# Respacing of the expert-choice (top-k) pieces within the vector engine's row loop for the later token blocks

A Trainium2 kernel in raw Bass, reviewed for correctness before it was run.

## The reference

~~~python
import math
import jax, jax.numpy as jnp
from jax import lax
import numpy as np
D_MODEL = 1024
BATCH = 1
SEQ = 1024
DEPTH = 1
MEM_LEN = 256
MLA_HEADS = 8
QK_NOPE_DIM = 64
QK_ROPE_DIM = 32
V_HEAD_DIM = 64
Q_LORA_RANK = 384
KV_LORA_RANK = 256
MLA_OUT = MLA_HEADS * V_HEAD_DIM
CONV_GROUPS = 8
CONV_DIM = 512
CONV_WIDTH = 3
GROUP_DIM = 64
MIX_WIDTH = MLA_OUT + CONV_DIM
IN_PROJ_COLS = Q_LORA_RANK + KV_LORA_RANK + QK_ROPE_DIM + 3 * CONV_DIM
ROPE_THETA = 10000.0
Q_BLOCK = 128
X_HEADS = 4
X_HEAD_DIM = D_MODEL // X_HEADS
PEER_HEADS = 8
PEER_KEYS = 128
PEER_EXPERTS = PEER_KEYS * PEER_KEYS
PEER_QDIM = 128
PEER_TOPK = 16
PEER_BLOCK = 128
EPS = 1e-6
kernel_name = 'hybrid_mla_shortconv_memxattn_peer'
def rmsnorm(t, g):
    tf = t.astype(jnp.float32)
    tf = tf * lax.rsqrt(jnp.mean(tf * tf, axis=-1, keepdims=True) + EPS)
    return (tf * g.astype(jnp.float32)).astype(t.dtype)
def rope_tables(positions, dim, dtype):
    inv = ROPE_THETA ** (-jnp.arange(0, dim, 2, dtype=jnp.float32) / dim)
    ang = positions.astype(jnp.float32)[..., None] * inv
    return jnp.cos(ang).astype(dtype), jnp.sin(ang).astype(dtype)
def apply_rope(t, cos, sin):
    half = t.shape[-1] // 2
    t1, t2 = t[..., :half], t[..., half:]
    return jnp.concatenate([t1 * cos - t2 * sin, t2 * cos + t1 * sin], axis=-1)
def mla_branch(c_q, c_kv, k_rope_raw, cos, sin, g_q, w_uq, g_kv, w_ukv):
    B, S, _ = c_q.shape
    q = (rmsnorm(c_q, g_q) @ w_uq).reshape(B, S, MLA_HEADS, QK_NOPE_DIM + QK_ROPE_DIM)
    q_nope = q[..., :QK_NOPE_DIM]
    q_rope = apply_rope(q[..., QK_NOPE_DIM:], cos[:, :, None, :], sin[:, :, None, :])
    kv = (rmsnorm(c_kv, g_kv) @ w_ukv).reshape(B, S, MLA_HEADS, QK_NOPE_DIM + V_HEAD_DIM)
    k_nope = kv[..., :QK_NOPE_DIM]
    v = kv[..., QK_NOPE_DIM:]
    k_rope = apply_rope(k_rope_raw, cos, sin)
    scale = 1.0 / math.sqrt(QK_NOPE_DIM + QK_ROPE_DIM)
    kpos = jnp.arange(S)
    def block(i):
        start = i * Q_BLOCK
        qn = lax.dynamic_slice_in_dim(q_nope, start, Q_BLOCK, axis=1)
        qr = lax.dynamic_slice_in_dim(q_rope, start, Q_BLOCK, axis=1)
        s = (jnp.einsum('bqhd,bkhd->bhqk', qn, k_nope)
             + jnp.einsum('bqhd,bkd->bhqk', qr, k_rope)).astype(jnp.float32) * scale
        qpos = start + jnp.arange(Q_BLOCK)
        mask = kpos[None, :] <= qpos[:, None]
        s = jnp.where(mask[None, None], s, -jnp.inf)
        p = jax.nn.softmax(s, axis=-1).astype(v.dtype)
        return jnp.einsum('bhqk,bkhd->bqhd', p, v)
    o = lax.map(block, jnp.arange(S // Q_BLOCK))
    return jnp.transpose(o, (1, 0, 2, 3, 4)).reshape(B, S, MLA_OUT)
def short_conv_branch(gate_b, gate_c, hx, conv_w):
    z = gate_c * hx
    zc = lax.conv_general_dilated(
        z, conv_w[:, None, :].astype(z.dtype), window_strides=(1,),
        padding=[(CONV_WIDTH - 1, 0)], dimension_numbers=('NWC', 'WIO', 'NWC'),
        feature_group_count=CONV_DIM)
    return gate_b * zc
def mixer_block(xn, cos, sin, w_in, g_q, w_uq, g_kv, w_ukv, conv_w, g_out, w_o):
    B, S, _ = xn.shape
    proj = xn @ w_in
    o1 = Q_LORA_RANK
    o2 = o1 + KV_LORA_RANK
    o3 = o2 + QK_ROPE_DIM
    o4 = o3 + CONV_DIM
    o5 = o4 + CONV_DIM
    y_mla = mla_branch(proj[..., :o1], proj[..., o1:o2], proj[..., o2:o3],
                       cos, sin, g_q, w_uq, g_kv, w_ukv)
    y_conv = short_conv_branch(proj[..., o3:o4], proj[..., o4:o5], proj[..., o5:], conv_w)
    y = jnp.concatenate([y_mla, y_conv], axis=-1).reshape(B, S, MIX_WIDTH // GROUP_DIM, GROUP_DIM)
    y = rmsnorm(y, g_out.reshape(MIX_WIDTH // GROUP_DIM, GROUP_DIM)).reshape(B, S, MIX_WIDTH)
    return y @ w_o
def memory_xattn(hn, memn, w_xq, w_xkv, w_xo):
    B, S, D = hn.shape
    M = memn.shape[1]
    q = (hn @ w_xq).reshape(B, S, X_HEADS, X_HEAD_DIM)
    kv = (memn @ w_xkv).reshape(B, M, 2, X_HEADS, X_HEAD_DIM)
    k, v = kv[:, :, 0], kv[:, :, 1]
    s = jnp.einsum('bshd,bmhd->bhsm', q, k).astype(jnp.float32) / math.sqrt(X_HEAD_DIM)
    p = jax.nn.softmax(s, axis=-1).astype(v.dtype)
    o = jnp.einsum('bhsm,bmhd->bshd', p, v).reshape(B, S, D)
    return o @ w_xo
def peer_ffn(hn, w_pq, sub_keys, u_experts, v_experts):
    B, S, D = hn.shape
    T = B * S
    xt = hn.reshape(T, D)
    q = (xt @ w_pq).reshape(T, PEER_HEADS, 2, PEER_QDIM // 2)
    s = jnp.einsum('thcd,hcnd->thcn', q, sub_keys).astype(jnp.float32)
    s_top, i_top = lax.top_k(s, PEER_TOPK)
    cand_s = (s_top[:, :, 0, :, None] + s_top[:, :, 1, None, :]).reshape(T, PEER_HEADS, PEER_TOPK * PEER_TOPK)
    cand_i = (i_top[:, :, 0, :, None] * PEER_KEYS + i_top[:, :, 1, None, :]).reshape(T, PEER_HEADS, PEER_TOPK * PEER_TOPK)
    best_s, best_pos = lax.top_k(cand_s, PEER_TOPK)
    experts = jnp.take_along_axis(cand_i, best_pos, axis=-1)
    gates = jax.nn.softmax(best_s, axis=-1).astype(hn.dtype)
    nb = T // PEER_BLOCK
    def block(args):
        xb, eb, gb = args
        u_sel = jnp.take(u_experts, eb, axis=0)
        a = jax.nn.gelu(jnp.einsum('td,thkd->thk', xb, u_sel)) * gb
        v_sel = jnp.take(v_experts, eb, axis=0)
        return jnp.einsum('thk,thkd->td', a, v_sel)
    out = lax.map(block, (xt.reshape(nb, PEER_BLOCK, D),
                          experts.reshape(nb, PEER_BLOCK, PEER_HEADS, PEER_TOPK),
                          gates.reshape(nb, PEER_BLOCK, PEER_HEADS, PEER_TOPK)))
    return out.reshape(B, S, D)
def setup_inputs(seed: int = 0) -> dict:
    key = jax.random.key(seed)
    ks = iter(jax.random.split(key, 32))
    f32 = jnp.float32
    def nrm(shape, scale):
        return jax.random.normal(next(ks), shape, f32) * scale
    def gain(shape):
        return 1.0 + 0.02 * jax.random.normal(next(ks), shape, f32)
    L = DEPTH
    x = jax.random.normal(next(ks), (BATCH, SEQ, D_MODEL), f32)
    mem = jax.random.normal(next(ks), (BATCH, MEM_LEN, D_MODEL), f32)
    offs = jax.random.randint(next(ks), (BATCH, 1), 0, 1024, dtype=jnp.int32)
    positions = offs + jnp.arange(SEQ, dtype=jnp.int32)[None, :]
    return {
        'x': x,
        'mem': mem,
        'positions': positions,
        'g_mix': gain((L, D_MODEL)),
        'w_in': nrm((L, D_MODEL, IN_PROJ_COLS), D_MODEL ** -0.5),
        'g_q': gain((L, Q_LORA_RANK)),
        'w_uq': nrm((L, Q_LORA_RANK, MLA_HEADS * (QK_NOPE_DIM + QK_ROPE_DIM)), Q_LORA_RANK ** -0.5),
        'g_kv': gain((L, KV_LORA_RANK)),
        'w_ukv': nrm((L, KV_LORA_RANK, MLA_HEADS * (QK_NOPE_DIM + V_HEAD_DIM)), KV_LORA_RANK ** -0.5),
        'conv_w': nrm((L, CONV_WIDTH, CONV_DIM), CONV_WIDTH ** -0.5),
        'g_out': gain((L, MIX_WIDTH)),
        'w_o': nrm((L, MIX_WIDTH, D_MODEL), MIX_WIDTH ** -0.5),
        'g_x': gain((L, D_MODEL)),
        'g_mem': gain((L, D_MODEL)),
        'w_xq': nrm((L, D_MODEL, D_MODEL), D_MODEL ** -0.5),
        'w_xkv': nrm((L, D_MODEL, 2 * D_MODEL), D_MODEL ** -0.5),
        'w_xo': nrm((L, D_MODEL, D_MODEL), D_MODEL ** -0.5),
        'g_ffn': gain((L, D_MODEL)),
        'w_pq': nrm((L, D_MODEL, PEER_HEADS * PEER_QDIM), D_MODEL ** -0.5),
        'sub_keys': nrm((L, PEER_HEADS, 2, PEER_KEYS, PEER_QDIM // 2), (PEER_QDIM // 2) ** -0.5),
        'u_experts': nrm((L, PEER_EXPERTS, D_MODEL), D_MODEL ** -0.5),
        'v_experts': nrm((L, PEER_EXPERTS, D_MODEL), PEER_HEADS ** -0.5),
        'g_final': gain((D_MODEL,)),
    }
def reference(x, mem, positions, g_mix, w_in, g_q, w_uq, g_kv, w_ukv, conv_w, g_out, w_o,
              g_x, g_mem, w_xq, w_xkv, w_xo, g_ffn, w_pq, sub_keys, u_experts, v_experts, g_final):
    cos, sin = rope_tables(positions, QK_ROPE_DIM, x.dtype)
    h = x
    for l in range(DEPTH):
        h = h + mixer_block(rmsnorm(h, g_mix[l]), cos, sin, w_in[l], g_q[l], w_uq[l],
                            g_kv[l], w_ukv[l], conv_w[l], g_out[l], w_o[l])
        h = h + memory_xattn(rmsnorm(h, g_x[l]), rmsnorm(mem, g_mem[l]),
                             w_xq[l], w_xkv[l], w_xo[l])
        h = h + peer_ffn(rmsnorm(h, g_ffn[l]), w_pq[l], sub_keys[l], u_experts[l], v_experts[l])
    return rmsnorm(h, g_final)
_drawn_inputs = setup_inputs
def setup_inputs(seed=0):
    import zlib
    import numpy as np
    out = dict(_drawn_inputs(seed))
    spreads = {}
    factors = {'g_q': 3.173, 'g_out': 2.716, 'g_x': 8.0, 'g_mem': 8.0, 'g_ffn': 22.886, 'g_final': 7.96}
    for name, (base, spread) in spreads.items():
        noise = np.random.default_rng([zlib.crc32(name.encode()), seed]).standard_normal(out[name].shape)
        drawn = base * np.exp(spread * noise) if base else spread * noise
        out[name] = __import__('jax').numpy.asarray(drawn.astype(out[name].dtype))
    for name, factor in factors.items():
        out[name] = (out[name] * factor).astype(out[name].dtype)
    return out
~~~

## The kernel before

This version passed the check below.

Parts that the change does not touch are left out, as marked.

~~~python
import math
from contextlib import ExitStack
import concourse.bass as bass
from concourse import mybir
F32 = mybir.dt.float32
BF16 = mybir.dt.bfloat16
U32 = mybir.dt.uint32
I32 = mybir.dt.int32
ALU = mybir.AluOpType
ACT = mybir.ActivationFunctionType
AX_X = mybir.AxisListType.X
P = 128
SEQ = 1024
D = 1024
KT = D // P
BLOCKS = SEQ // P
MEM = 256
HEADS = 8
NOPE, ROPE, VDIM = 64, 32, 64
HALF = ROPE // 2
QK = NOPE + ROPE
QRANK, KVRANK = 384, 256
QT, KVT = QRANK // P, KVRANK // P
LT = QT + KVT
CONV = 512
TAPS = 3
GROUPS, GDIM = 16, 64
XHEADS, XDIM = 4, 256
PHEADS, PKEYS, PDIM = 8, 128, 64
TOPK = 16
EXPERTS = PHEADS * TOPK
EPS = 1e-6
NEG = -1e30
LOWEST = -3e38
ROUNDER = 1.5 * 2 ** 23
TURN_PARTS = (6.28125, 0.0019350051879882812, 2 * math.pi - 6.28125 - 0.0019350051879882812)
PI_BELOW = 3.1415925
HALFC = 512
HB = 2
NG = BLOCKS // HB
GT = HB * P
HH = HB * HEADS
WRING = 4
HSLOTS = 3
WCHUNK = 2048
RING = 6
RECTS = [(0, 1, 16), (1, 1, 8), (2, 2, 5), (4, 4, 3), (8, 8, 1)]
CAND = sum(ni * nj for _, ni, nj in RECTS)
PAIRS = SEQ * TOPK * PHEADS // P // 2
BLOCK_PAIRS = EXPERTS // 2
RR = 8
OWN, ROWS_A_TURN = 3, 4
DIAGS = 4
HHALF = PHEADS // 2
LEAD = 16
PARTS = [(0, 0, 1), (0, 1, 1), (0, 2, 2), (0, 4, 4)] + [(b, hd, HHALF) for b in range(1, BLOCKS) for hd in (0, HHALF)]
PART_AT = {(b * EXPERTS + hd * TOPK) // 2: n for n, (b, hd, _) in enumerate(PARTS)}
PARTS_BEFORE = [sum(first < b for first, *_ in PARTS) for b in range(BLOCKS + 1)]
ROOM = {"x": 3, "xT": 1, "c": 3, "kr": 1, "gc": 3, "hx": 3, "gb": 3, "q": 1, "kv": 1, "qT": 1, "head": 1, "oT": 1,
        "wo": 3, "hT": 2, "xq": 2, "xs": 1, "pT": 2, "ox": 1, "cb": 2, "nT": 2, "pq": 3, "ps": 1}
FEWER = {"x": 3, "gc": 1, "hx": 1, "gb": 1, "wo": 1, "kr": 1, "hT": 1, "pT": 1, "oT": 1, "ps": 1}
FIRST_UNITS = 13
ROOMS = [dict((stage, 0) for stage in ROOM)] + [dict((stage, n - (FEWER.get(stage, 0) if g == 1 else 0)) for stage, n in ROOM.items()) for g in range(1, NG)]
STAGES = [("x", 1), ("xT", 2 * HB), ("c", 3), ("kr", 1), ("gc", 2), ("hx", 2), ("gb", 2), ("q", 2 * HB), ("kv", 2 * HB),
# ... lines 65 to 67 left out
HALVED = ("head", "wo", "pT", "cb", "nT", "pq", "ps")
# ... lines 69 to 77 left out
HALVED_PAIRS = halved_pairs()
# ... lines 79 to 85 left out
KEEP_AT = 8
assert all(units_before_keys(g) > (2 * g - 2) * BLOCK_PAIRS + (KEEP_AT if g > 1 else 2 * KEEP_AT) for g in range(1, NG))
ROWS = SEQ * EXPERTS // P
OWNED = [n % ROWS_A_TURN < OWN and not (n // 2 in HALVED_PAIRS and n % 2) for n in range(ROWS)]
OWN_BEFORE = [sum(OWNED[:n]) for n in range(ROWS + 1)]
ADDED_BEFORE = [n - OWN_BEFORE[n] for n in range(ROWS + 1)]
POOL_CONSTS = 23
LATENTS = [(0, 2), (2, 1), (3, 2)]
G_MIX, G_Q, G_KV, G_OUT, G_X, G_MEM = 0, KT, KT + QT, KT + QT + KVT, 2 * KT + QT + KVT, 3 * KT + QT + KVT
G_COLS = 4 * KT + QT + KVT
# ... lines 96 to 109 left out
C_CQ, C_CKVR, C_CONV, C_UQ, C_UKV, C_HEAD, C_O, C_XQ, C_XK, C_XV, C_XO, C_PQ, C_KEYS = 0, 2, 4, 10, 12, 13, 16, 20, 24, 25, 26, 30, 32
CHUNKS = 35
HRING = 4
KEY_PARTS = 2
KEY_CHUNKS = 2 * KEY_PARTS
LATE_XW, LATE_WO, LATE_XQ = 4, 20, 22
LATE_STEPS = [4] * LATE_XW + [1] * (LATE_WO - LATE_XW)
LATE_ENDS = [sum(LATE_STEPS[:f + 1]) for f in range(LATE_WO)]
LATE_AT_TURN = [1, 1, 1, 1, 2, 1, 2, 1, 2, 1, 2, 1] + [2, 2, 2, 1, 1, 1, 1, 0]
# ... lines 119 to 170 left out
JOBS = bank_jobs()
JOB = {(part, stage, i): n for n, (part, stage, i, _) in enumerate(JOBS)}
EMPTIER = [who for *_, who in JOBS]
COUNT = [EMPTIER[:n + 1].count(who) for n, who in enumerate(EMPTIER)]
# ... lines 175 to 196 left out
CHUNK_LAST = chunk_last_jobs()
# ... lines 198 to 204 left out
CHUNK_IN = chunk_arrivals()
# ... lines 206 to 215 left out
TURNS = turn_counts()
KB = 1024
FIRST_BYTE = 16512
LAST_BYTE = 229344
def layer_kernel(nc, w, out):
    ctx = ExitStack()
    with ctx:
# ... lines 223 to 226 left out
        def sem(name):
            return ctx.enter_context(nc.semaphore(name))
        def dram(name, shape):
            return nc.dram_tensor(name, shape, F32, kind="Internal").ap()
        w = dict(w, xk=dram("xk_d", [1, P, WCHUNK]), xv=dram("xv_d", [1, P, WCHUNK]))
        keys_d = dram("keys_d", [HEADS, QK, SEQ])
        vals_d = dram("vals_d", [HEADS, P, BLOCKS, VDIM])
        where = [0.0]
        def own(name, shape, dt=F32):
# ... lines 236 to 242 left out
        gcol = own("gcol", [P, G_COLS])
        cos_t = own("cos_t", [P, BLOCKS, HALF])
        sin_t = own("sin_t", [P, BLOCKS, HALF])
        convw = own("convw", [P, TAPS, 4])
        ones = own("ones", [P, 2])
# ... lines 248 to 305 left out
        T = own("T", [P, KT, GT])
# ... lines 307 to 334 left out
        memx = at("memx", s0 + 8, [P, 2, D])
        ang = at("ang", r0 + 32, [P, 4, BLOCKS, HALF])
        xqs = at("xqs", r0, [P, 4, WCHUNK])
        values_0 = at("values_0", r0 + 32, [P, 3, WCHUNK])
# ... lines 339 to 341 left out
        xo_2b = at("xo_2b", s0 + 24, [P, D])
        posf = at("posf", r0 + 36, [P, BLOCKS])
        invf = at("invf", r0 + 37, [P, HALF])
        posi = at("posi", r0 + 38, [P, BLOCKS], I32)
        ps = ctx.enter_context(nc.psum_tensor("ps", [P, 8, HALFC], F32))
        acc = ps[:, 6:8, :].rearrange("p a c -> p (a c)")
# ... lines 348 to 461 left out
        def _(sp):
# ... lines 463 to 577 left out
            for s in range(2):
                sp.wait_ge(out_stored[s], 16 * (BLOCKS // 2))
        @block.gpsimd
        def _(pool):
# ... lines 582 to 604 left out
            assert done[0] == POOL_CONSTS, done[0]
            for n in range(BLOCKS * EXPERTS):
                b, k = n // EXPERTS, n % EXPERTS
                if n % 2 == 0 and n // 2 in PART_AT:
# ... lines 609 to 625 left out
        def _(act):
# ... lines 627 to 636 left out
            def row_work():
                for p in range(PAIRS + 5):
                    b, at_pair = p // BLOCK_PAIRS, p % BLOCK_PAIRS
                    if at_pair == ((KEEP_AT if b else 2 * KEEP_AT) if (b + 1) % HB else BLOCK_PAIRS - 8) and b + 1 < BLOCKS:
                        keep_h(b + 1)
                    if at_pair == 2 and b:
                        act.wait_ge(sums_out, b)
                        act.drain()
                        act.activation(hn_junk[(b - 1) % 3][:], acc_v[:, (b - 1) % 2, :], ACT.Square, accum_out=fss[:, (b - 1) % 2:(b - 1) % 2 + 1])
                        act.drain()
                        root(fstd[:, (b - 1) % 2:(b - 1) % 2 + 1], fss[:, (b - 1) % 2:(b - 1) % 2 + 1], D).then_inc(froot_set, 1)
                    if at_pair == 4 and b:
                        act.wait_ge(out_set, b)
                        act.dma_start(out[(b - 1) * P:b * P, :], acc_v[:, (b - 1) % 2, :]).then_inc(out_stored[(b - 1) % 2], 16)
                    if p < PAIRS:
                        for r in range(2):
                            n, k = 2 * p + r, 2 * at_pair + r
                            act.wait_ge(dot_set, n + 1)
                            act.activation(gelu[:, p % 4, r:r + 1], dots[:, p % 4, r:r + 1], ACT.Gelu_apprx_tanh)
# ... lines 656 to 1345 left out
                    for j in range(2):
                        block_cross_values(1, j)
                    take(work, 2)
                    for i in (1, 3):
                        cross_out(i, 2)
                    take(work, 1)
                    for i in range(2, 4):
                        turn_normed(i)
                    block_queries(1, spaced(work, 2, 32))
                    scores(1, 0)
                    for i in range(2, 4):
                        queries(i, 2)
                    for b in range(HB):
                        scores(b, 1)
                    return
                take(work, ROOMS[g]["hT"] - 1)
                for i in range(2 * HB):
                    turn_stream(i)
                take(work, 1)
                emptied(pe, g, "hT", 2 * HB - 1)
                for i in range(2 * HB):
                    cross_queries(i)
                for i in range(2 * HB):
                    take(work, ROOMS[g]["xs"])
                    cross_scores(i)
                take(work, ROOMS[g]["pT"])
                for i in range(2 * HB):
                    turn_cross(i)
                for i in range(2 * HB):
                    take(work, ROOMS[g]["ox"])
                    cross_values(i)
                for i in range(2 * HB):
                    cross_out(i, ROOMS[g]["cb"])
                take(work, ROOMS[g]["nT"])
                for i in range(2 * HB):
                    turn_normed(i)
                emptied(pe, g, "nT", 2 * HB - 1)
                for j in range(2):
                    for i in (2 * j, 2 * j + 1):
                        queries(i, ROOMS[g]["pq"])
                    for b in range(HB):
                        take(work, ROOMS[g]["ps"])
                        scores(b, j)
            pe.wait_ge(pool_set, POOL_CONSTS)
            for i in range(4):
                pe.wait_ge(scaled_set, i // 2 + 1)
                turn("m", "mT", i, lambda k: mems[:, i // 2, (4 * (i % 2) + k) * P:(4 * (i % 2) + k + 1) * P])
            emptied(pe, "m", "mT", 3)
            memory_keys()
            late = late_work()
            work = row_work()
            front(0, work)
            for g in range(1, NG):
                front(g, work)
            rest_of(work)
        @block.vector
        def _(dve):
            def topk(part):
                b, first_hd, heads = PARTS[part]
                emptied(dve, b // HB, "ps", b % HB * 4 + 2 * (first_hd // HHALF) + 1)
                psc = scores_s[:, b % HB]
                steps_t, picks_t = steps[b % HB][:, first_hd:first_hd + heads], picks[b % HB][:, first_hd:first_hd + heads]
                sets = [(c, hd) for c in range(2) for hd in range(heads)]
                for first in range(0, len(sets), 4):
                    some = sets[first:first + 4]
                    def scores(c, hd):
                        return psc[:, c * PHEADS + first_hd + hd, :]
                    for c, hd in some:
                        dve.max(best_v[:, c * heads + hd, 0:8], scores(c, hd))
                    dve.drain()
                    yield
                    for c, hd in some:
                        n = c * heads + hd
                        dve.max_index(best_i[:, n, 0:8], best_v[:, n, 0:8], scores(c, hd))
                        dve.match_replace(scores(c, hd), best_v[:, n, 0:8], scores(c, hd), LOWEST)
                    dve.drain()
                    yield
                    for c, hd in some:
                        dve.max(best_v[:, c * heads + hd, 8:16], scores(c, hd))
                    dve.drain()
                    for c, hd in some:
                        n = c * heads + hd
                        dve.max_index(best_i[:, n, 8:16], best_v[:, n, 8:16], scores(c, hd))
                    yield
                dve.drain()
                both = 2 * heads
                dve.tensor_copy(best_f[:, 0:both], best_i[:, 0:both])
                v4 = best_v[:, 0:both].rearrange("p (c h) k -> p h c k", h=heads)
                first = 0
                for i0, ni, nj in RECTS:
                    a = v4[:, :, 0, i0:i0 + ni].unsqueeze(3).to_broadcast([P, heads, ni, nj])
                    c = v4[:, :, 1, 0:nj].unsqueeze(2).to_broadcast([P, heads, ni, nj])
                    d = cand_v[:, 0:heads, first:first + ni * nj].rearrange("p h (i j) -> p h i j", i=ni)
                    dve.tensor_tensor(d, a, c, ALU.add)
                    first += ni * nj
                dve.drain()
                dve.tensor_copy(hops[:, 0:both, 0:1], best_f[:, 0:both, 0:1])
                dve.tensor_tensor(hops[:, 0:both, 1:], best_f[:, 0:both, 1:], best_f[:, 0:both, 0:TOPK - 1], ALU.subtract)
                yield
                for hd in range(heads):
                    dve.max(top_v[:, hd, 0:8], cand_v[:, hd, :])
                dve.drain()
                for hd in range(heads):
                    dve.max_index(top_p[:, hd, 0:8], top_v[:, hd, 0:8], cand_v[:, hd, :])
                    dve.match_replace(cand_r[:, hd, :], top_v[:, hd, 0:8], cand_v[:, hd, :], LOWEST)
                dve.drain()
                yield
                for hd in range(heads):
                    dve.max(top_v[:, hd, 8:16], cand_r[:, hd, :])
                dve.drain()
                for hd in range(heads):
                    dve.max_index(top_p[:, hd, 8:16], top_v[:, hd, 8:16], cand_r[:, hd, :])
                dve.tensor_tensor(part_gates(part).rearrange("p (h k) -> p h k", h=heads), top_v[:, 0:heads],
                                  top_v[:, 0:heads, 0:1].to_broadcast([P, heads, TOPK]), ALU.subtract).then_inc(gate_in, 1)
                dve.drain()
                yield
                wide = [P, heads, TOPK, TOPK]
                dve.tensor_copy(pos_h[:, 0:heads], top_p[:, 0:heads])
                dve.drain()
                dve.tensor_tensor(steps_t, pos_h[:, 0:heads].unsqueeze(3).to_broadcast(wide),
                                  starts[:].unsqueeze(1).unsqueeze(1).to_broadcast(wide), ALU.is_ge)
                dve.drain()
                dve.tensor_tensor(picks_t, steps_t, start_steps[:].unsqueeze(1).unsqueeze(1).to_broadcast(wide), ALU.mult)
                dve.drain()
                dve.tensor_reduce(start_f[:, 0:heads], picks_t, AX_X, ALU.add)
                dve.drain()
                yield
                dve.tensor_tensor(off_h[:, 0:heads], pos_h[:, 0:heads], start_f[:, 0:heads], ALU.subtract)
                dve.tensor_tensor(picks_t, steps_t, hops[:, 0:heads].unsqueeze(2).to_broadcast(wide), ALU.mult)
                dve.drain()
                dve.tensor_reduce(sel_f[:, 0, 0:heads * TOPK].rearrange("p (h k) -> p h k", h=heads), picks_t, AX_X, ALU.add)
                dve.tensor_tensor(steps_t, off_h[:, 0:heads].unsqueeze(3).to_broadcast(wide),
                                  ranks[:].unsqueeze(1).unsqueeze(1).to_broadcast(wide), ALU.is_ge)
                dve.drain()
                yield
                dve.tensor_tensor(picks_t, steps_t, hops[:, heads:both].unsqueeze(2).to_broadcast(wide), ALU.mult)
                dve.drain()
                dve.tensor_reduce(sel_f[:, 1, 0:heads * TOPK].rearrange("p (h k) -> p h k", h=heads), picks_t, AX_X, ALU.add)
                dve.drain()
                some = slice(0, heads * TOPK)
                dve.scalar_tensor_tensor(out=sel_f[:, 0, some], in0=sel_f[:, 0, some], scalar=float(PKEYS), in1=sel_f[:, 1, some],
                                         op0=ALU.mult, op1=ALU.add)
                dve.drain()
                dve.tensor_copy(idx[:, b % 2, first_hd * TOPK:(first_hd + heads) * TOPK], sel_f[:, 0, some]).then_inc(idx_set, 1)
                dve.drain()
                yield
            def normalise_gates(part):
                heads = PARTS[part][2]
                g3 = part_gates(part).rearrange("p (h k) -> p h k", h=heads)
                dve.wait_ge(gate_exp, part + 1)
                dve.tensor_reduce(gsum[:, 0:heads], g3, AX_X, ALU.add)
                dve.drain()
                dve.reciprocal(grin[:, 0:heads], gsum[:, 0:heads])
                dve.drain()
                dve.tensor_tensor(g3, g3, grin[:, 0:heads].unsqueeze(2).to_broadcast([P, heads, TOPK]), ALU.mult).then_inc(gate_set, 1)
            def add_sums(b):
                dve.wait_ge(mm_set, OWN_BEFORE[(b + 1) * EXPERTS])
                dve.wait_ge(ax_set, ADDED_BEFORE[(b + 1) * EXPERTS])
                dve.tensor_tensor(acc_v[:, b % 2, :], acc_v[:, b % 2, :], acc, ALU.add).then_inc(sums_out, 1)
            def finish(b):
                col = b % 2
                dve.wait_ge(froot_set, b + 1)
                dve.reciprocal(frin[:, col:col + 1], fstd[:, col:col + 1])
                dve.drain()
                if b == 0:
                    dve.wait_ge(fin_in, 16)
                dve.scalar_tensor_tensor(out=acc_v[:, col, :], in0=acc_v[:, col, :], scalar=frin[:, col:col + 1], in1=g_fin[:],
                                         op0=ALU.mult, op1=ALU.mult).then_inc(out_set, 1)
            def product(n):
                b, k = n // EXPERTS, n % EXPERTS
                dve.wait_ge(rows_in[n % RR], 16 * (n // RR + 1))
                dve.tensor_tensor_reduce(out=rows[n % RR][:, 0:D], in0=rows[n % RR][:, 0:D], in1=hn[:, b % 3, :], scale=1.0,
                                         scalar=0.0, op0=ALU.mult, op1=ALU.add,
                                         accum_out=dots[:, n // 2 % 4, n % 2:n % 2 + 1]).then_inc(dot_set, 1)
            def add_row(n):
                b = n // EXPERTS
                if ADDED_BEFORE[n] == ADDED_BEFORE[b * EXPERTS]:
                    dve.wait_ge(h_set, b + 1)
                dve.wait_ge(av_set, n + 1)
                if ADDED_BEFORE[n]:
                    dve.wait_ge(ax_set, ADDED_BEFORE[n])
                dve.scalar_tensor_tensor(out=acc_v[:, b % 2, :], in0=rows[n % RR][:, D:2 * D],
                                         scalar=weight[:, n // 2 % 4, n % 2:n % 2 + 1], in1=acc_v[:, b % 2, :],
                                         op0=ALU.mult, op1=ALU.add).then_inc(ax_set, 1)
            def choices():
                for part in range(len(PARTS)):
                    yield from topk(part)
                    yield "part"
            chosen = choices()
            parts_done = [0]
            def piece(upto):
                if parts_done[0] < upto and next(chosen, None) == "part":
                    parts_done[0] += 1
            def row_work():
                for p in range(PAIRS + 5):
                    b, at_pair = p // BLOCK_PAIRS, p % BLOCK_PAIRS
                    if p < 30:
                        piece(3 if p < FIRST_UNITS + 1 else 4)
                    elif at_pair < 28 and at_pair % 2:
                        piece(PARTS_BEFORE[b] + 2)
                    if b + 1 < BLOCKS and (b + 1) % HB and (28 <= at_pair < 42 if b < HB else 48 <= at_pair < 62):
                        piece(PARTS_BEFORE[b + 1] + 1)
                    if b + 1 < BLOCKS and (b + 1) % HB == 0 and at_pair >= BLOCK_PAIRS - LEAD:
                        piece(PARTS_BEFORE[b + 1] + 1)
                    if p + 2 in PART_AT:
                        assert parts_done[0] > PART_AT[p + 2]
                    if p >= BLOCK_PAIRS and at_pair == 1:
                        add_sums(b - 1)
                    if p >= BLOCK_PAIRS and at_pair == 3:
                        finish(b - 1)
                    if p < PAIRS:
                        product(2 * p)
                        if p in PART_AT:
                            normalise_gates(PART_AT[p])
                        product(2 * p + 1)
                    if 1 <= p <= PAIRS and not OWNED[2 * p - 1]:
                        add_row(2 * p - 1)
                    yield
            def gains(first, tiles):
                return gcol[:, first:first + tiles].unsqueeze(2).to_broadcast([P, tiles, P])
            def scale_x(g):
                dve.wait_ge(root_set, roots(g, 1))
                dve.reciprocal(rinv[:, 0:HB], std[:, 0:HB])
                dve.drain()
                for b in range(HB):
                    dve.tensor_scalar((xn if g else xs)[:, b, :], (xs if g else h)[:, b, :], rinv[:, b:b + 1], None, ALU.mult).then_inc(scaled_set, 1)
            def turned_x(g, i):
                b, q = i // 2, i % 2
                filled(dve, g, "xT", i)
                dve.tensor_tensor(T[:, 4 * q:4 * q + 4, tokens(b)], bank(g, "xT", i).rearrange("p (k t) -> p k t", k=4),
                                  gains(G_MIX + 4 * q, 4), ALU.mult).then_inc(dve_out, 1)
            def memory_keys():
                for part in range(KEY_PARTS):
                    if part == 1:
                        for i in range(2 * HB):
                            turned_x(0, i)
                    filled(dve, "m", "kv", 2 * part + 1)
                    dve.tensor_copy(xkT[:, 4 * part + 2:4 * part + 4, :], bank("m", "kv", 2 * part + 1).rearrange("p (k m) -> p k m", k=2))\
                        .then_inc(dve_out, 1)
            def late_out(f):
                dve.wait_ge(late_set, f + 1)
                if f < LATE_XW:
                    dve.tensor_copy(xv[:, f % 2, half_cols(f // 2)], late_bank(f)).then_inc(late_dve, 1)
                elif f < LATE_WO:
                    dve.tensor_copy(late_xw(f), late_bank(f)).then_inc(late_dve, 1)
                else:
                    dve.tensor_tensor(h[:, 1, half_cols(f - LATE_WO)], h[:, 1, half_cols(f - LATE_WO)], late_bank(f), ALU.add)\
                        .then_inc(late_dve, 1)
            def add_to_h(g, stage, i):
                half, b = i // HB, i % HB
                filled(dve, g, stage, i)
                if g and stage == "wo" and i == 0:
                    dve.wait_ge(stream_set, g)
                dve.tensor_tensor(h[:, b, half_cols(half)], h[:, b, half_cols(half)], bank(g, stage, i), ALU.add)\
                    .then_inc(dve_out, 1)
            def front(g, work):
                if g:
                    first = min(2, ROOMS[g]["x"])
                    take(work, first)
                    if g > 1:
                        scale_x(g)
                    take(work, ROOMS[g]["x"] - first)
                    for i in range(2 * HB):
                        take(work, ROOMS[g]["xT"])
                        turned_x(g, i)
                take(work, 3 * ROOMS[g]["c"])
                take(work, ROOMS[g]["kr"])
                take(work, 2 * ROOMS[g]["gc"])
                emptied(dve, g, "ss", 0)
                dve.reciprocal(rinv[:, 4:4 + 2 * HB], std[:, 4:4 + 2 * HB]).then_inc(latr_set, 1)
                dve.tensor_copy(z[:, :, 0:2], zt[:])
                for i in range(2):
                    take(work, ROOMS[g]["hx"])
                    filled(dve, g, "hx", i)
                    emptied(dve, g, "gc", i)
                    dve.tensor_tensor(z[:, 2 * i:2 * i + 2, 2:], gcb[:, 2 * i:2 * i + 2, :],
                                      bank(g, "hx", i).rearrange("p (m t) -> p m t", m=2), ALU.mult).then_inc(dve_out, 1)
                dve.drain()
                if g == 0:
                    dve.wait_ge(taps_in, 16 * 3)
                for m in range(4):
                    dve.tensor_scalar(T2[:, 4 + m, :], z[:, m, 0:GT], convw[:, 0, m:m + 1], None, ALU.mult)
                dve.drain()
                for k in (1, 2):
                    for m in range(4):
                        dve.scalar_tensor_tensor(out=T2[:, 4 + m, :], in0=z[:, m, k:k + GT], scalar=convw[:, k, m:m + 1],
                                                 in1=T2[:, 4 + m, :], op0=ALU.mult, op1=ALU.add)
                    dve.drain()
                dve.tensor_copy(zt[:], z[:, :, GT:])
                dve.drain()
                for i in range(2):
                    take(work, ROOMS[g]["gb"])
                    filled(dve, g, "gb", i)
                    dve.tensor_tensor(T2[:, 4 + 2 * i:6 + 2 * i, :], T2[:, 4 + 2 * i:6 + 2 * i, :],
                                      bank(g, "gb", i).rearrange("p (m t) -> p m t", m=2), ALU.mult).then_inc(dve_out, 1)
                def turned_pairs(b):
                    tile = qk[b % 2]
                    emptied(dve, g, "kr", 0)
                    dve.tensor_copy(tile[:, HEADS:, NOPE:], krs[:, b, :].unsqueeze(1).to_broadcast([P, HEADS, ROPE]))
                    emptied(dve, g, "kv", 2 * b + 1)
                    dve.drain()
                    t1, t2 = tile[:, :, NOPE:NOPE + HALF], tile[:, :, NOPE + HALF:]
                    cos = cos_t[:, g * HB + b, :].unsqueeze(1).to_broadcast([P, 2 * HEADS, HALF])
                    sin = sin_t[:, g * HB + b, :].unsqueeze(1).to_broadcast([P, 2 * HEADS, HALF])
                    dve.tensor_tensor(rtmp[:, 0], t1, sin, ALU.mult)
                    dve.tensor_tensor(rtmp[:, 1], t2, sin, ALU.mult)
                    dve.drain()
                    dve.tensor_tensor(t1, t1, cos, ALU.mult)
                    dve.tensor_tensor(t2, t2, cos, ALU.mult)
                    dve.drain()
                    dve.tensor_tensor(t1, t1, rtmp[:, 1], ALU.subtract)
                    dve.tensor_tensor(t2, t2, rtmp[:, 0], ALU.add).then_inc(qk_set, 1)
                def group_roots(b):
                    emptied(dve, g, "gss", b)
                    two = gsq[:, 2 * b:2 * b + 2, :].rearrange("p m t -> p (m t)")
                    dve.reciprocal(two, two)
                    dve.drain()
                    for m in range(2 * b, 2 * b + 2):
                        dve.scalar_tensor_tensor(out=T2[:, 4 + m, :], in0=T2[:, 4 + m, :],
                                                 scalar=gcol[:, G_OUT + 4 + m:G_OUT + 5 + m], in1=gsq[:, m, :],
                                                 op0=ALU.mult, op1=ALU.mult).then_inc(yc_set, 1)
                for b in range(HB + 1):
                    if b < HB:
                        take(work, 2 * ROOMS[g]["q"] + 2 * ROOMS[g]["kv"])
                        if b:
                            group_roots(b - 1)
                        turned_pairs(b)
                    if b:
                        take(work, 2 * ROOMS[g]["qT"])
                group_roots(HB - 1)
                def biggest(i):
                    n = key_blocks(g, i) * P
                    dve.wait_ge(score_set, g * HH + i + 1)
                    dve.tensor_reduce(nmx[:, i % 4:i % 4 + 1], head_scores(i, n), AX_X, ALU.max, negate=True).then_inc(max_set, 1)
                for i in range(HH + 4):
                    take(work, ROOMS[g]["head"])
                    if i < HH:
                        biggest(i)
                    if g == 0:
                        for f in late_at(i):
                            if f % 2:
                                late_out(f)
                dve.wait_ge(o_out, 2 * g + 2)
                for b in range(HB):
                    dve.tensor_reduce(oss[:, b, :], osq[:, b, :].rearrange("p (h d) -> p h d", h=HEADS), AX_X, ALU.add)
                dve.tensor_tensor(ostd[:], rsum[:], rsum[:], ALU.mult)
                dve.drain()
                dve.scalar_tensor_tensor(out=ostd[:], in0=ostd[:], scalar=VDIM * EPS, in1=oss[:], op0=ALU.mult, op1=ALU.add)\
                    .then_inc(oss_set, 1)
                if g == 0:
                    late_out(LATE_WO - 5)
                first = min(1, HB * ROOMS[g]["oT"])
                take(work, first)
                dve.wait_ge(root_set, roots(g, 2))
                dve.reciprocal(orin[:], orin[:])
                dve.drain()
                for b in range(HB):
                    o3 = ot[:, b, :].rearrange("p (h d) -> p h d", h=HEADS)
                    dve.tensor_tensor(o3, o3, orin[:, b, :].unsqueeze(2).to_broadcast([P, HEADS, VDIM]), ALU.mult)\
                        .then_inc(ot_set, 1)
                if g == 0:
                    late_out(LATE_WO - 3)
                take(work, HB * ROOMS[g]["oT"] - first)
                for b in range(HB):
                    filled(dve, g, "oT", b)
                    dve.tensor_tensor(T2[:, 0:4, tokens(b)], bank(g, "oT", b).rearrange("p (k t) -> p k t", k=4),
                                      gains(G_OUT, 4), ALU.mult).then_inc(dve_out, 1)
                if g == 0:
                    late_out(LATE_WO - 1)
                def turned_h(i):
                    b, q = i // 2, i % 2
                    filled(dve, g, "hT", i)
                    if i == 0 and g + 1 < NG:
                        dve.wait_ge(vals_stored, 16 * (g + 1))
                    dve.tensor_tensor(T[:, 4 * q:4 * q + 4, tokens(b)], bank(g, "hT", i).rearrange("p (k t) -> p k t", k=4),
                                      gains(G_X + 4 * q, 4), ALU.mult).then_inc(dve_out, 1)
                def spread(b):
                    emptied(dve, g, "xs", HB + b)
                    dve.reciprocal(xrin[:, b, :], xsum[:, b, :])
                    dve.drain()
                    x4 = xprobs[:, b, :].rearrange("p (h m) -> p h m", h=XHEADS)
                    dve.tensor_tensor(x4, x4, xrin[:, b, :].unsqueeze(2).to_broadcast([P, XHEADS, MEM]), ALU.mult)\
                        .then_inc(xprob_set, 1)
                def cross_biggest(i):
                    half, b = i // HB, i % HB
                    filled(dve, g, "xs", i)
                    dve.tensor_reduce(xmx[:, b, 2 * half:2 * half + 2], bank(g, "xs", i).rearrange("p (h m) -> p h m", h=2),
                                      AX_X, ALU.max, negate=True)
                    dve.drain()
                    dve.tensor_scalar(xbias[:, b, 2 * half:2 * half + 2], xmx[:, b, 2 * half:2 * half + 2],
                                      rinv[:, 12 + b:13 + b], None, ALU.mult).then_inc(xmax_set, 1)
                def inverse(first, n, root_no):
                    dve.wait_ge(root_set, roots(g, root_no))
                    dve.reciprocal(rinv[:, first:first + n], std[:, first:first + n])
                    dve.drain()
                def normed(b):
                    dve.wait_ge(gffn_in, 16 * (g + 1))
                    dve.scalar_tensor_tensor(out=hn[:, (g * HB + b) % 3, :], in0=h[:, b, :], scalar=rinv[:, 16 + b:17 + b],
                                             in1=g_ffn[:], op0=ALU.mult, op1=ALU.mult).then_inc(hn_set, 1)
                if g == 0:
                    for i in (0, 2):
                        add_to_h(g, "wo", i)
                    for i in range(2):
# ... lines 1749 to 1819 left out
            a = [ang[:, k] for k in range(4)]
            dve.tensor_tensor(a[0], posf[:].unsqueeze(2).to_broadcast([P, BLOCKS, HALF]),
                              invf[:].unsqueeze(1).to_broadcast([P, BLOCKS, HALF]), ALU.mult)
            dve.drain()
            dve.tensor_scalar(a[1], a[0], 1.0 / (2 * math.pi), ROUNDER, ALU.mult, ALU.add)
# ... lines 1825 to 1855 left out
def kernel(**inputs):
# ... lines 1857 to 1864 left out
    arrays = {
        "x": one["x"], "mem": one["mem"],
        "pos": one["positions"].reshape(BLOCKS, P).T,
        "inv_freq": (np.float32(10000.0) ** (-np.arange(0, ROPE, 2, dtype=np.float32) / np.float32(ROPE)))[None],
        "gcol": np.concatenate([one[k].reshape(-1, P).T for k in ("g_mix", "g_q", "g_kv", "g_out", "g_x", "g_mem")], 1),
# ... lines 1870 to 1886 left out
    w = {k: nc.dram_tensor("in_" + k, a.shape, mybir.dt.from_np(a.dtype), kind="ExternalInput").ap() for k, a in arrays.items()}
    for name in ("cross_a", "cross_b"):
        w[name] = nc.dram_tensor(name, [4, P, WCHUNK], F32, kind="Internal").ap()
    out = nc.dram_tensor("out", [1, SEQ, D], F32, kind="ExternalOutput").ap()
# ... lines 1891 to 1893 left out
~~~

## The change

The vector engine interleaves PEER expert selection for the next block, cut into small pieces, with row products of the current block. For blocks from `HB` on, the pieces of the next block's first half used to run back to back late in the block. They are now issued on every second pair, starting at pair 32 or 34, so that selection work spreads evenly and row products are held up less. The first group keeps its old windows.

~~~diff
--- before.py
+++ after.py
@@ -1542,11 +1542,11 @@
                     if p < 30:
                         piece(3 if p < FIRST_UNITS + 1 else 4)
                     elif at_pair < 28 and at_pair % 2:
                         piece(PARTS_BEFORE[b] + 2)
-                    if b + 1 < BLOCKS and (b + 1) % HB and (28 <= at_pair < 42 if b < HB else 48 <= at_pair < 62):
+                    if b + 1 < BLOCKS and (b + 1) % HB and (28 <= at_pair < 42 if b < HB else at_pair in range(32, 60, 2)):
                         piece(PARTS_BEFORE[b + 1] + 1)
-                    if b + 1 < BLOCKS and (b + 1) % HB == 0 and at_pair >= BLOCK_PAIRS - LEAD:
+                    if b + 1 < BLOCKS and (b + 1) % HB == 0 and (at_pair >= BLOCK_PAIRS - LEAD if b < HB else at_pair in range(34, 62, 2)):
                         piece(PARTS_BEFORE[b + 1] + 1)
                     if p + 2 in PART_AT:
                         assert parts_done[0] > PART_AT[p + 2]
                     if p >= BLOCK_PAIRS and at_pair == 1:
~~~

## The check

The check is the build for the chip, then a run in the instruction-level simulator with its race detector on. The run must end, and the outputs must be finite and agree with the reference within bounds. The ways it can end:

A. it passes
B. a data race: two accesses to the same memory (SBUF, PSUM or DRAM) that nothing orders, a PSUM bank conflict among them
C. a semaphore race: a wait that different increments can meet, or an increment or clear that is not ordered with a wait and can change what the wait sees
D. deadlock or hang: instructions wait on each other for ever, whether the build finds the cycle, the simulator stops, or the run times out
E. NaN or inf turns up in an output or on the way
F. wrong values: finite, but they differ from the reference by more than the check allows
G. a read of memory that was never written or still holds another tile's data, or an access out of bounds
H. the build refuses the kernel: no space, an operand or instruction that the hardware rules do not allow, or a check of the builder such as low-precision accumulation
I. the chip stops the program with an error

## The review, before the run

**Piece counts.** With `heads = 4`, `topk` has two passes of three yields, then six more. The `"part"` marker makes 13 calls. `range(32, 60, 2)` and `range(34, 62, 2)` each give 14. The previous half runs on odd pairs below 28, also 14 calls, and `piece(upto)` cannot run past its part. The last useful call falls at pair 56 or 58, before `assert parts_done[0] > PART_AT[p + 2]` tests at pair 62. The build assertion holds.

**Buffers.** `best_v`, `cand_v`, `hops` and `top_p` appear only in vector-engine code here, in unchanged program order with drains. `idx[:, b % 2]` for block b+1 was last used by block b-1, whose gathers completed before its products did. Gates go through `gate_in`, `gate_exp` and `gate_set`, with counts unchanged. An earlier end to the first half's use of `scores_s` does not hurt its next writer. The placement of `steps` and `picks` is not shown, but their indexing by block and head suits reuse of consumed score space. Arithmetic is unchanged.

**Same-group window (b even).** Block b+1 belongs to the group whose scores were finished one block earlier, so starting at pair 32 waits for nothing new.

**Next-group window (b odd, b >= HB).** This place deserves the least trust. The first piece executes `emptied(dve, b // HB, "ps", ...)`, which needs the next group's first score banks. Those come from `front(g)`, which the PE, ACT and the vector engine each interleave with row units through `take(work, n)`. The wait is safe only if the scores come earlier in that order.

Units of `front(0)`: 2 + 2·2 + 1 + 2 + 2·2 = 13, matching `FIRST_UNITS`.

Units of `front(g)` for g >= 2:
- x 3, xT 4, c 9, kr 1, gc 6, hx 6 and gb 6 make 35.
- q and kv 8 and qT 4 make 47; head 20 makes 67; oT 2 makes 69.
- wo 12 makes 81 and hT 2 makes 83.
- xq 4·2 makes 91. No take for it is visible around `cross_queries(i)`, so it must lie inside, once per call.
- xs 4, pT 2, ox 4, cb 8 and nT 2 make 111.
- Two `queries` at 3 and one `ps` unit put `scores(0, 0)` at 118. The whole front is 127.

Group 1, less `FEWER`, totals 105 and reaches `scores(0, 0)` after 99.
- Group 1: 13 + 99 = 112, exactly the start of the old and unchanged `LEAD` window (64 + 48).
- Group 2: starts at 118, scores after 236. The old window opened at 192 + 48 = 240. The new one opens at 192 + 34 = 226.
- Group 3: starts at 245, scores after 363. The old window opened at 368, the new one at 354.

At p = 226 the vector engine therefore enters `topk` for block 4 and waits for group 2's `ps` item 1. It is then about 108 units into `front(2)`, still inside the cb stage. Its last cb `add_to_h` and `normed(1)` lie behind the wait in its own stream. The PE runs all four `turn_normed(i)` and `emptied(pe, g, "nT", 2 * HB - 1)` before any `queries`, so it needs that normalised block before scoring.

The row path closes a second cycle. `product(452)` sits behind the wait, so `dot_set` stops. ACT's `act.wait_ge(dot_set, n + 1)` then stops, and with it the weighted rows the PE must pass to reach unit 236. The streams are in order, so nothing can overtake.

No visible assertion relates this window to the `ps` position; the only one checks the deadline. The Trainium skill's "Debugging Trainium Hangs" names an unsatisfiable set of waits as a usual cause of a hang.

**Remaining doubt.** The xq and wo take counts are in hidden lines. If xq were taken once (2 units), group 2's scores would come at 224 and the window would just fit. Four matmul items comparable to wo and cb make that unlikely.

Chances: A 0.13, B 0.03, C 0.01, D 0.78, E 0.01, F 0.02, G 0.01, H 0.01, I 0.00.

Forecast: D

## The result

The version deadlocked.

~~~text
DeadlockException: Deadlock detected!
simulate(): machine quiescent with 26 timeline(s) still parked — deadlock:
  core 0 I-16204: parked on DeviceAcquire { device: Engine { engine: PE, component: WAIT_STAGE }, role: OTHER, parts: DeviceParts { mask: 65535, mode: 0 } }
  core 0 I-16204: parked on SemWait { wait: SyncWait { sync_type: semaphore, id: 185, ant_name: Some("diag_set"), wait_mode: sem_ge_imm, wait_value: Some(293), wait_reg: None }, receive_overhead_ns: 29 }
  core 0 I-16205: parked on DeviceAcquire { device: Engine { engine: PE, component: WAIT_STAGE }, role: OTHER, parts: DeviceParts { mask: 65535, mode: 0 } }
  core 0 I-16207: parked on DeviceAcquire { device: Engine { engine: PE, component: WAIT_STAGE }, role: OTHER, parts: DeviceParts { mask: 65535, mode: 0 } }
  core 0 I-16208: parked on DeviceAcquire { device: Engine { engine: PE, component: WAIT_STAGE }, role: OTHER, parts: DeviceParts { mask: 65535, mode: 0 } }
  core 0 I-16210: parked on DeviceAcquire { device: Engine { engine: PE, component: WAIT_STAGE }, role: OTHER, parts: DeviceParts { mask: 65535, mode: 0 } }
  core 0 I-21716: parked on SemWait { wait: SyncWait { sync_type: semaphore, id: 135, ant_name: Some("act_out"), wait_mode: sem_ge_imm, wait_value: Some(164), wait_reg: None }, receive_overhead_ns: 7 }
  core 0 I-21717: parked on DeviceAcquire { device: Engine { engine: DVE, component: WAIT_STAGE }, role: OTHER, parts: DeviceParts { mask: 65535, mode: 0 } }
  core 0 I-21718: parked on DeviceAcquire { device: Engine { engine: DVE, component: WAIT_STAGE }, role: OTHER, parts: DeviceParts { mask: 65535, mode: 0 } }
  core 0 I-21719: parked on DeviceAcquire { device: Engine { engine: DVE, component: WAIT_STAGE }, role: OTHER, parts: DeviceParts { mask: 65535, mode: 0 } }
  core 0 I-21720: parked on DeviceAcquire { device: Engine { engine: DVE, component: WAIT_STAGE }, role: OTHER, parts: DeviceParts { mask: 65535, mode: 0 } }
  core 0 I-2485: parked on SemWait { wait: SyncWait { sync_type: semaphore, id: 184, ant_name: Some("ax_set"), wait_mode: sem_ge_imm, wait_value: Some(160), wait_reg: None }, receive_overhead_ns: 8 }
  core 0 I-479: parked on SemWait { wait: SyncWait { sync_type: semaphore, id: 134, ant_name: Some("bank_set"), wait_mode: sem_ge_imm, wait_value: Some(232), wait_reg: None }, receive_overhead_ns: 0 }
  core 0 I-8270: parked on SemWait { wait: SyncWait { sync_type: semaphore, id: 182, ant_name: Some("dot_set"), wait_mode: sem_ge_imm, wait_value: Some(453), wait_reg: None }, receive_overhead_ns: 8 }
[cut]
~~~

## The repair

A later version passed the same check. Against the failing version:

~~~diff
--- before.py
+++ after.py
@@ -1539,19 +1539,19 @@
             def row_work():
                 for p in range(PAIRS + 5):
                     b, at_pair = p // BLOCK_PAIRS, p % BLOCK_PAIRS
                     if p < 30:
                         piece(3 if p < FIRST_UNITS + 1 else 4)
                     elif at_pair < 28 and at_pair % 2:
                         piece(PARTS_BEFORE[b] + 2)
                     if b + 1 < BLOCKS and (b + 1) % HB and (28 <= at_pair < 42 if b < HB else at_pair in range(32, 60, 2)):
                         piece(PARTS_BEFORE[b + 1] + 1)
-                    if b + 1 < BLOCKS and (b + 1) % HB == 0 and (at_pair >= BLOCK_PAIRS - LEAD if b < HB else at_pair in range(34, 62, 2)):
+                    if b + 1 < BLOCKS and (b + 1) % HB == 0 and at_pair >= BLOCK_PAIRS - LEAD:
                         piece(PARTS_BEFORE[b + 1] + 1)
                     if p + 2 in PART_AT:
                         assert parts_done[0] > PART_AT[p + 2]
                     if p >= BLOCK_PAIRS and at_pair == 1:
                         add_sums(b - 1)
                     if p >= BLOCK_PAIRS and at_pair == 3:
                         finish(b - 1)
                     if p < PAIRS:
                         product(2 * p)
~~~

## Why

The fault is the second window changed in the vector engine's `row_work`: `at_pair >= BLOCK_PAIRS - LEAD if b < HB else at_pair in range(34, 62, 2)`. It opens the selection of the next group's first block before that group's scores can exist in program order.

`BLOCK_PAIRS` is 64, so b = 3 covers pairs 192 to 255. The previous part is complete by then: block 3's second half gets 14 calls on odd pairs below 28 and needs 13. The first trip of the new window is at_pair 34, which is p = 192 + 34 = 226. That call enters `topk` for block 4. Its first wait is `emptied(dve, b // HB, "ps", b % HB * 4 + 2 * (first_hd // HHALF) + 1)`, a wait for group 2's "ps" item 1.

In code order on the vector engine, this wait comes before `product(2 * p)` of the same trip, which is `product(452)`. The products before it, rows 0 to 451, leave `dot_set` at 452.

The scalar engine's row loop at p = 226, r = 0 runs `act.wait_ge(dot_set, n + 1)` with n = 452, so it needs 453. The message shows exactly that: `dot_set` parked with `wait_value: Some(453)`. The instruction parked just ahead of the queued DVE entries, I-21716, waits for `act_out` to reach 164. By its name this is the scalar engine's count of emptied banks; the body of `emptied` is left out.

So both streams stand at unit 226. The vector engine waits for an emptying that lies later in the scalar engine's stream. The scalar engine waits for a product that lies behind the vector engine's wait. Neither stream can overtake itself.

The unit counts agree, with the "wo" and "xq" takes, which stand in lines left out, counted once per item. `front(0)` takes 13 units, group 1 takes 105, and group 2 takes 118 before `scores(0, 0)`. The scores therefore follow 236 units. The old window opened at p = 240, four units later; the new one opened ten units too early. By the same count, group 3's window would open at 354 against scores after 363. The run never got that far.

The PE's wait for `diag_set` to reach 293 fits a PE starved of weighted rows. The lines that raise `diag_set` are left out, so its place in the chain is inferred. The engines of the waits on `ax_set` 160 and `bank_set` 232 are not printed. They may only be victims.

The repair restores `at_pair >= BLOCK_PAIRS - LEAD` for every block, so the wait comes after 236 units again. This cures the order and does not merely quiet the check. The repaired version keeps `at_pair in range(32, 60, 2)` for odd next blocks and passes, so that half of the change does not cause the deadlock by itself.

The piece-count assertion could not help. `assert parts_done[0] > PART_AT[p + 2]` tests only that selection finishes early enough, never that it starts late enough.

## On a chip

Yes, it should hang on a chip too: the cycle lies in the program order of two in-order streams, so no timing resolves it. The Trainium skill's "Debugging Trainium Hangs" lists an unsatisfiable set of semaphore waits among the usual causes of a hang. No chip run is shown.

## The review in hindsight

The review was right, and the deciding step was the unit count: "Group 2: starts at 118, scores after 236. The old window opened at 192 + 48 = 240. The new one opens at 192 + 34 = 226." The run parked at that very unit, with `dot_set` wanting 453, and the review had named `product(452)` as the blocked row. It also cleared the same-group window, which the repair keeps.

The message shows one of the review's two cycles. The review put first the cycle through the last cb `add_to_h`, `normed(1)` and the PE's "nT" wait, and called the row path "a second cycle". The message shows the row path: the scalar engine stands on `dot_set`, and the PE stands on `diag_set`. Whether the first cycle would also have held is not shown by the run.

The doubt about the hidden xq takes was fairly marked. The deadlock at 226 shows that the emptying of group 2's first scores does not come before that unit in order, against the alternative figure of 224.

## What to carry to other kernels

When interleaved work is moved earlier in an in-order stream, find each wait inside the moved work and place its producer in every other stream by unit count. Check the earliest legal start as well as the deadline, since an assertion on completion says nothing about a start that is too early. Where one edit shifts two windows, check each separately: here one waited on scores already finished, and the other on a group still in progress.
